# A change to a kernel

A Trainium2 kernel in raw Bass. Each change is traced through the code before it is run; then its result is given, and at the end why.

## The inputs

From the reference program:

~~~python
D_MODEL = 2048
BATCH = 1
SEQ = 256
DEPTH = 1
GRID_W = 64
CTX_LEN = 256
EPS = 1e-6
N_BRANCH = 3
N_MOD = 6
N_HEADS = 16
N_KV_HEADS = 4
HEAD_DIM = 128
GROUP = N_HEADS // N_KV_HEADS
ROPE_PAIRS = HEAD_DIM // 4
ROPE_THETA = 10000.0
Q_BLOCK = 128
Q_WIDTH = N_HEADS * HEAD_DIM
KV_WIDTH = N_KV_HEADS * HEAD_DIM
LRU_WIDTH = D_MODEL
LRU_BLOCKS = 16
LRU_BLOCK = LRU_WIDTH // LRU_BLOCKS
LRU_CONV = 4
LRU_C = 8.0
SC_WIDTH = D_MODEL
SC_CONV = 3
PEER_HEADS = 8
PEER_NKEYS = 128
PEER_EXPERTS = PEER_NKEYS * PEER_NKEYS
PEER_QDIM = 256
PEER_TOPK = 16
PEER_BLOCK = 64
IN_SPLITS = (Q_WIDTH, KV_WIDTH, KV_WIDTH, LRU_WIDTH, LRU_WIDTH, SC_WIDTH, SC_WIDTH, SC_WIDTH, N_BRANCH * D_MODEL)
IN_WIDTH = Q_WIDTH + 2 * KV_WIDTH + 2 * LRU_WIDTH + 3 * SC_WIDTH + N_BRANCH * D_MODEL
kernel_name = 'hybrid_dit_gqa_rglru_shortconv_peer'
~~~

The reference program's inputs, by name, type and shape:

~~~text
x: float32 [1, 256, 2048]
c: float32 [1, 2048]
ctx: float32 [1, 256, 2048]
c_ctx: float32 [2048]
w_mod: float32 [1, 2048, 12288]
b_mod: float32 [1, 12288]
norm_mix: float32 [1, 2048]
norm_ffn: float32 [1, 2048]
w_in: float32 [1, 2048, 19456]
q_norm: float32 [1, 128]
k_norm: float32 [1, 128]
lru_conv_w: float32 [1, 4, 2048]
lru_conv_b: float32 [1, 2048]
lru_wa: float32 [1, 2, 16, 128, 128]
lru_ba: float32 [1, 2, 2048]
lru_wx: float32 [1, 2, 16, 128, 128]
lru_bx: float32 [1, 2, 2048]
lru_lambda: float32 [1, 2, 2048]
sc_conv_w: float32 [1, 3, 2048]
sc_conv_b: float32 [1, 2048]
w_o_attn: float32 [1, 2048, 2048]
w_o_lru: float32 [1, 2048, 2048]
w_o_sc: float32 [1, 2048, 2048]
w_out: float32 [1, 2048, 2048]
peer_wq: float32 [1, 2048, 2048]
peer_k1: float32 [1, 8, 128, 128]
peer_k2: float32 [1, 8, 128, 128]
peer_u: float32 [1, 16384, 2048]
peer_v: float32 [1, 16384, 2048]
~~~

## The kernel

This version passes the check below. Parts that the changes do not touch are left out, as marked.

~~~python
import numpy as np
import concourse.bass as bass
from concourse import mybir
from contextlib import ExitStack
F32 = mybir.dt.float32
F32R = mybir.dt.float32r
U32 = mybir.dt.uint32
ALU = mybir.AluOpType
ACT = mybir.ActivationFunctionType
AX = mybir.AxisListType
P = 128
D = 2048
KT = D // P
T = 256
CW = 256
WIDE = 512
NW = D // WIDE
HK = KT // 2
NCH = D // CW
HEADS, KVH, HD = 16, 4, 128
GRID_W = 64
ROPE_PAIRS = HD // 4
EPS = 1e-6
LRU_TAPS, SC_TAPS = 4, 3
PH, NKEYS, TOPK = 8, 128, 16
EXPERTS = NKEYS * NKEYS
RING = 4
PIECE = HK // 2
SPLITS = 4
# ... lines 30 to 34 left out
MOD_H = 2 * 2 * NCH
LRU0 = MOD_H
# ... lines 37 to 55 left out
class Steps:
    def __init__(self, sem, names, primed=False):
        self.sem, self.names, self.ahead, self.next = sem, list(names), len(names) if primed else 0, 0
        assert len(set(self.names)) == len(self.names)
    def inc(self, name):
        assert self.names[self.next % len(self.names)] == name, (name, self.names[self.next % len(self.names)])
        self.next += 1
        return self.sem, 1
    def at(self, i, name):
        return self.sem, i * len(self.names) + (self.ahead + self.names.index(name) + 1)
ARENA = 212800
def build(nc, a_stream, a_params, a_consts, a_x, a_ctx, a_gates, a_crow, a_wmod, a_bmod, a_gffn, a_keys, a_u, a_v, out):
    ctx = ExitStack()
    with ctx:
# ... lines 70 to 72 left out
        def sem(name):
            return ctx.enter_context(nc.semaphore(name))
        OFF = -(-nc.sbuf_base // 32) * 32
        ctx.enter_context(nc.sbuf_tensor("arena", [P, ARENA // 4 + 8], F32))
        def sb(name, offset, shape, dt=F32):
            size = int(np.prod(shape[1:])) * 4
            assert offset % 32 == 0 and offset + size <= ARENA, (name, offset, size)
            return nc.alloc_sbuf_tensor_at(name, shape, dt, offset=OFF + offset)
        HB = HK * CW * 4
        W = [sb(f"w{s}", s * HB, [P, HK, CW]) for s in range(RING)]
        R_SPLIT = RING * HB
        PB = PIECE * CW * 4
        wh = [sb(f"wh{i}", R_SPLIT + i * PB, [P, PIECE, CW], F32R) for i in range(SPLITS)]
        wl = [sb(f"wl{i}", R_SPLIT + (SPLITS + i) * PB, [P, PIECE, CW], F32R) for i in range(SPLITS)]
# ... lines 87 to 90 left out
        hc, hx = [[both[:, w, i, :, :] for i in (0, 1)] for w in (0, 1)]
        R_BR = 131072
        br = pair("br", R_BR)
        R_Y = 163840
        y = sb("y", R_Y, [P, 2, D])
# ... lines 96 to 99 left out
        R_D = R_C + 1312 + CCW * 4
        ones = sb("ones", R_D, [P, P])
        sT = sb("sT", R_D + 512, [P, KT, 2])
        mcol = sb("mcol", R_D + 640, [P, 2 * KT, 2])
        cof = sb("cof", R_D + 896, [P, 2, 2 * KT])
        tiny = sb("tiny", R_D + 1152, [P, 2])
        def pc(name, i=0, n=1):
            return par[:, PCOLS[name][0] + i:PCOLS[name][0] + i + n]
        ident = con[:, 0:P]
        rotm = con[:, P:2 * P]
        cosT = con[:, 2 * P:2 * P + T]
        sinT = con[:, 2 * P + T:2 * P + 2 * T]
# ... lines 112 to 123 stand in the diff
        ub = sb("ub", o, [P, 2, 2 * T]); o += 4096
        tt_ = sb("tt", o, [P, 2, 2 * T]); o += 4096
        aa = sb("aa", o, [P, 2, 2 * T]); o += 4096
        sq = sb("sq", o, [P, 2, 2 * T]); o += 4096
        iu = sb("iu", o, [P, 2, 2 * T]); o += 4096
        hf = sb("hf", o, [P, 2 * T]); o += 2048
        hb = sb("hb", o, [P, 2 * T]); o += 2048
# ... lines 131 to 156 left out
        st = sb("st", R_D + 3264, [P, 8, 4])
# ... lines 158 to 167 left out
        NU, NV = 4, 8
        U = [sb(f"u{i}", R_HX + 16384 + 8192 * i, [P, D]) for i in range(NU)]
        V = [sb(f"v{i}", at, [P, D]) for i, at in enumerate(
# ... lines 171 to 204 left out
        ps = ctx.enter_context(nc.psum_tensor("ps", [P, 8, 2 * T], F32))
        arrived = [sem(f"arrived{s}") for s in range(RING)]
        piece_used = sem("piece_used")
        hi_done, lo_done = sem("hi_done"), sem("lo_done")
        apart_count = [sem("apart_dve"), sem("apart_pool")]
        par_in, xs_in = sem("par_in"), sem("xs_in")
        wg_in, x2_in, m_in = sem("wg_in"), sem("x2_in"), sem("m_in")
        mr_in = [sem(f"mr_in{i}") for i in range(NM)]
        products_done, m2_in = sem("products_done"), sem("m2_in")
        crow_in, brow_in, m_stored = sem("crow_in"), sem("brow_in"), sem("m_stored")
        rows_in = sem("rows_in")
        keys_in, x2_stored, last_in, stored = sem("keys_in"), sem("x2_stored"), sem("last_in"), sem("stored")
# ... lines 217 to 232 stand in the diff
                   [f"{w}{b}" for w in ("r0_", "i0_", "r1_", "i1_", "t0_", "t1_", "e0_", "e1_", "sq")] + ([] if b else ["gs"])], primed=True)
        VT = Steps(sem("dve_taps"), [f"tap{b}{k}" for b in (0, 1) for k in range(4)], primed=True)
        VL = Steps(sem("dve_lru"), [w for b in (0, 1) for w in [f"{w}{b}" for w in ("iu", "rc", "n1", "n2")] + ([] if b else ["gp", "gx"])
                   + [f"{w}{b}" for w in ("a", "dq", "dr", "sf", "sc", "sx", "hs")] + ([] if b else ["gl"])
                   + [f"{w}{b}" for w in ("ly", "bh", "bl")]], primed=True)
        VZ = Steps(sem("dve_pad"), ["lru", "sc"])
        AO = [Steps(sem(f"act_out{b}"), ["sg"], primed=True) for b in range(3)]
        VO = [Steps(sem(f"dve_out{b}"), ["z"] + ["ya"] * (b > 0), primed=True) for b in range(3)]
# ... lines 241 to 243 left out
        AC = Steps(sem("act_silu"), ["sig"])
# ... lines 245 to 249 left out
        AK = Steps(sem("act_kv"), [f"{w}{h}" for h in range(KVH) for w in ("sq", "rt")])
        PK = Steps(sem("pe_kv"), [f"{w}{h}" for h in range(KVH) for w in ("ss", "rot")])
        SB = (4, 5, 2)
        units = [(c, hh, qt) for c in (0, 1) for hh in (0, 1) for qt in (0, 1)]
        def of_half(name, units_, c):
            return [f"{name}{c}{hh}{qt}" for hh, qt in (divmod(n, 2) for n in units_)]
        PN = Steps(sem("pe_qnorm"), ["ss", "rot"], primed=True)
        AN = Steps(sem("act_qnorm"), ["sq", "rt"], primed=True)
        VN = Steps(sem("dve_qnorm"), ["rc", "qn", "t1", "t2", "qr"], primed=True)
# ... lines 259 to 261 left out
        AQ = Steps(sem("act_q"), [w for c in (0, 1) for w in
                   of_half("ex", (0, 1, 2), c) + of_half("pt", (0,), c) + of_half("ex", (3,), c) + of_half("pt", (1, 2, 3), c)], primed=True)
        two_steps = lambda a, b, n, c: of_half(a, (n,), c) + of_half(b, (n,), c)
        VQ = Steps(sem("dve_q"), [w for c in (0, 1) for w in
                   two_steps("mx", "nm", 0, c) + two_steps("mx", "nm", 1, c) + two_steps("rs", "pn", 0, c)
                   + two_steps("mx", "nm", 2, c) + two_steps("rs", "pn", 1, c) + two_steps("mx", "nm", 3, c)
                   + two_steps("rs", "pn", 2, c) + [f"av{c}0", f"al{c}0"] + two_steps("rs", "pn", 3, c) + [f"av{c}1", f"al{c}1"]],
                   primed=True)
        staged = sem("staged")
        AS = Steps(sem("act_sc"), ["cg0", "cg1"], primed=True)
        VS = Steps(sem("dve_sc"), [w for i in (0, 1) for w in [f"cu{i}"] + [f"k{k}{b}_{i}" for k in range(SC_TAPS) for b in (0, 1)] + [f"{w}{i}" for w in ("bg", "bh", "bl")]], primed=True)
        VW = Steps(sem("dve_wout"), [f"{w}{c}{t}" for c in (0, 1) for t in (0, 1) for w in ("m", "a")], primed=True)
        VF = Steps(sem("dve_ffn"), ["g1", "rc0"] + [f"{w}{t}{half}" for half in (0, 1) for t in (0, 1) for w in ("hm", "ha")] + ["acc0"])
        AF = Steps(sem("act_ffn"), ["ss0", "ss1", "rt"] + [f"hT{k}" for k in range(KT)])
        PF = Steps(sem("pe_ffn"), [f"hT{k}" for k in range(KT)])
        PR = Steps(sem("pe_route"), ["s0", "s1"])
# ... lines 278 to 280 left out
        VR = Steps(sem("dve_route"), [w + f"_{t}" for t in (0, 1) for w in top + ["cand", "ma2", "ia2", "mr2", "mb2", "ib2",
                   "fi", "nm", "hi", "lo", "fp", "o1", "p1", "e1", "o2", "p2", "e2", "idx", "rg", "gt"]])
        AG = Steps(sem("act_gelu"), ["sg0", "sg1"])
        AE = Steps(sem("act_experts"), [f"dg{t}{k}" for t in (0, 1) for k in range(TOPK)], primed=True)
        VE = Steps(sem("dve_experts"), [w for t in (0, 1) for w in [f"d{t}{k}" for k in range(TOPK)]
                   + [f"{w}{t}" for w in ("g1", "g2", "g3", "g4", "w")]], primed=True)
# ... lines 287 to 293 stand in the diff
        def apart(engine):
            engine.sem_inc(apart_count[engine is nc.gpsimd], 1)
        @block.sync
        def _(sp):
            for s in range(RING):
                sp.dma_start(W[s][:, :, :], a_stream[s].rearrange("p (k n) -> p k n", n=CW)).then_inc(arrived[s], 16)
            def load(i, s):
                sp.dma_start(W[s][:, :, :], a_stream[bass.ds(i * RING + s, 1), :, :].rearrange("o p (k n) -> (o p) k n", n=CW))\
                    .then_inc(arrived[s], 16)
            def by_pe(i0, i1):
                with sp.Fori(i0, i1) as i:
# ... lines 305 to 311 stand in the diff
                    load(i, s)
            by_pe(WQ0 // RING + 1, HALVES // RING)
            for t in (0, 1):
                sp.wait_ge(*VX.at(0, f"o{t}"))
                sp.dma_start(out[t], acc[:, t, :]).then_inc(stored, 16)
            sp.wait_ge(stored, 32)
        @block.tensor
        def _(pe):
            for st_ in PRIMED_P:
                pe.sem_inc(st_.sem, st_.ahead)
            mm = nc.tensor.matmul
            def pieces(first, turn, per, p0, n):
                for p in range(p0, p0 + n):
                    pe.wait_ge(lo_done, turn * per + 2 * (first - LRU0) + p + 1)
                    yield (p - p0) * PIECE, wh[p % SPLITS], wl[p % SPLITS]
            def proj(first, turn, p0, outs, moving, per=8, part=range(4)):
                for p in part:
                    (k0, hi, lo), = pieces(first, turn, per, p0 + p, 1)
                    for kk in range(PIECE):
                        k = p * PIECE + kk
                        started = set()
                        for blk in (0, 1):
                            cols = slice(blk * P, (blk + 1) * P)
                            for w, parts in ((hi, (0, 1)), (lo, (0,))):
                                for i, src in enumerate(moving):
                                    bank, c0 = outs(blk, i)
                                    for part_ in parts:
                                        last = mm(ps[:, bank, c0:c0 + T], w[:, kk, cols], src[part_][:, k, :],
                                                  start=(k == 0 and bank not in started), stop=(k == KT - 1), skip_group_check=True)
                                        started.add(bank)
                    last.then_inc(piece_used, 1)
            def proj_both(first, turn, p0, banks, per=8, part=range(4)):
                for p in part:
                    (k0, hi, lo), = pieces(first, turn, per, p0 + p, 1)
                    for kk in range(PIECE):
                        k = p * PIECE + kk
                        for blk in (0, 1):
                            cols = slice(blk * P, (blk + 1) * P)
                            for n, (w, part_) in enumerate(((hi, 0), (hi, 1), (lo, 0))):
                                last = mm(ps[:, banks + blk, :].rearrange("p (s t) -> p s t", s=2), w[:, kk, cols], both[:, :, part_, k, :],
                                          start=(k == 0 and n == 0), stop=(k == KT - 1 and n == 2), skip_group_check=True)
                    last.then_inc(piece_used, 1)
            def tokens(first, turn, per, p0, outs, still):
                for p in range(4):
                    (k0, hi, lo), = pieces(first, turn, per, p0 + p, 1)
                    for kk in range(PIECE):
                        k = p * PIECE + kk
                        for t, (src, tile) in enumerate(still):
                            out_, first_in_bank = outs(t)
                            cols = slice(tile * P, (tile + 1) * P)
                            mm(out_, src[0][:, k, cols], hi[:, kk, :], start=(k == 0 and first_in_bank), stop=False, skip_group_check=True)
                            mm(out_, src[0][:, k, cols], lo[:, kk, :], start=False, stop=False, skip_group_check=True)
                            last = mm(out_, src[1][:, k, cols], hi[:, kk, :], start=False, stop=(k == KT - 1), skip_group_check=True)
                    last.then_inc(piece_used, 1)
            def wide(first, turn, per, p0, bank, src, part=range(8)):
                for p in part:
                    (k0, hi, lo), = pieces(first, turn, per, p0 + p, 1)
                    hi, lo = (x[:, :, :].rearrange("p (k a) n -> p k (a n)", a=2) for x in (hi, lo))
                    for kk in (0, 1):
                        k = 2 * p + kk
                        for t in (0, 1):
                            rows = slice(t * P, (t + 1) * P)
                            mm(ps[:, bank + t, :], src[0][:, k, rows], hi[:, kk, :], start=(k == 0), stop=False)
# ... lines 375 to 410 stand in the diff
                    pe.wait_ge(*(AL.at(j, "e1_0") if b else AL.at(j - 1, "e1_1")))
                    pe.wait_ge(*(VL.at(j, "iu0") if b else VL.at(j - 1, "iu1")))
                    for d in (0, 1):
                        for w in (0, 1):
                            mm(ps[:, 3 + 2 * w + d, :], wg[:, b, 2 * d + w, :], ub[:, b, :], start=True, stop=True)\
                                .then_inc(*PL.inc(f"g{b}{d}{'ri'[w]}"))
                pe.wait_ge(*VL.at(j - 1, "gl"))
                proj(LRU0, j, 4, lambda blk, i: (2, blk * T), (hx,))
                pe.wait_ge(wg_in, j * 16 + 16)
                gate_products(0)
                if more:
                    pe.wait_ge(*AD.at(j, "pad1"))
                    proj_both(LRU0, j, 8, 0)
                gate_products(1)
            with pe.Fori(0, NCH - 1) as j:
                lru_turn(j, True)
            lru_turn(NCH - 1, False)
            def out_turn(n, h0, j, between=None):
                pe.wait_ge(*AO[n].at(j - 1, "sg"))
                wide(h0, j, 16, 0, 0, hx)
                if between is not None:
                    between(j)
                if n == 0:
                    pe.wait_ge(*VL.at(NCH - 1, "bl1"))
                elif n == 1:
                    pe.wait_ge(*VQ.at(KVH - 1, "al11"))
                else:
                    pe.wait_ge(*VS.at(NCH // 2 - 1, "bl1"))
                pe.wait_ge(*VO[n].at(j - 1, "z"))
# ... lines 440 to 443 left out
            def turned_y(j):
                pe.wait_ge(*VO[2].at(j, "ya"))
                if j:
                    pe.wait_ge(*YL.at(j - 1, "l1"))
                for kk in range(4):
                    for t in (0, 1):
                        last = nc.tensor.transpose(ps[:, 4 + kk // 2, (kk % 2 * 2 + t) * P:(kk % 2 * 2 + t + 1) * P],
# ... lines 451 to 493 left out
            def attention_turn(g, more):
                for c in (0, 1):
# ... lines 496 to 503 left out
                    def turned(m):
# ... lines 505 to 508 left out
                        for kt in range(4):
                            last = nc.tensor.transpose(ps[:, 6, kt * P:(kt + 1) * P], pr[:, n % 3, kt * P:(kt + 1) * P], ident)
                        last.then_inc(*PQ.inc(f"t{c}{hh}{qt}"))
                    def weighted(hh):
# ... lines 513 to 515 left out
                        for kt in range(4):
                            last = mm(ps[:, 7, 0:T], vS[:, kt, :], pT[:, hh, kt, :], start=(kt == 0), stop=(kt == 3))
# ... lines 518 to 579 left out
            for k in range(KT):
# ... lines 581 to 584 left out
                for t in (0, 1):
                    last = nc.tensor.transpose(ps[:, 4 + k % 4, t * P:(t + 1) * P], hN[:, t, k * P:(k + 1) * P], ident)
                last.then_inc(*PF.inc(f"hT{k}"))
            pe.wait_ge(*AF.at(0, f"hT{KT - 1}"))
            def route(turn, slot0):
                for q in (0, 1):
                    s = slot0 + q
                    pe.wait_ge(arrived[s], turn * 16 + 16 * (WQ0 // RING + 1))
                    for kk in range(HK):
                        k = q * HK + kk
                        for blk in (0, 1):
                            last = mm(ps[:, 4, blk * T:(blk + 1) * T], W[s][:, kk, blk * P:(blk + 1) * P], hT[:, k, :],
                                      start=(k == 0 and blk == 0), stop=(k == KT - 1), skip_group_check=True)
                    last.then_inc(piece_used, 2)
            def scores(h, first=False):
# ... lines 600 to 603 left out
                for t in (0, 1):
                    for s in (0, 1):
                        last = mm(ps[:, 5 + t, s * NKEYS:(s + 1) * NKEYS], qT[:, s, t * P:(t + 1) * P], keys[:, s, :],
                                  start=(s == 0), stop=True, skip_group_check=True)
                    last.then_inc(*PR.inc(f"s{t}"))
            def experts(h, *tiles):
                for t in tiles:
                    for k in range(TOPK):
# ... lines 612 to 614 left out
                        if k == 0:
                            pe.wait_ge(*(VA.at(h, "ac0") if t else VA.at(h - 1, "ac1")))
                        for b in range(4):
                            last = mm(ps[:, b, :], dg[:, k % 4, :], V[n % NV][:, b * 512:(b + 1) * 512],
                                      start=(k == 0), stop=(k == TOPK - 1))
                        last.then_inc(*PE_.inc(f"v{t}{k}"))
# ... lines 621 to 624 left out
            with pe.Fori(0, PH // 2 - 1) as i:
# ... lines 626 to 633 left out
        def _(act):
            for st_ in PRIMED_A:
                act.sem_inc(st_.sem, st_.ahead)
            fn = nc.scalar.activation
            act.dma_start(par[:, :], a_params).then_inc(par_in, 16)
            act.dma_start(con[:, :], a_consts).then_inc(par_in, 16)
            act.dma_start(xs[:, 0:2, :], a_ctx.rearrange("(t p) d -> p t d", p=P)).then_inc(xs_in, 16)
            act.dma_start(xs[:, 2:4, :], a_x.rearrange("(t p) d -> p t d", p=P)).then_inc(xs_in, 16)
            act.wait_ge(par_in, 32)
# ... lines 643 to 667 stand in the diff
            split(LRU0, 0, 0, 5)
            split(LRU0, 0, 0, 6)
            def pads(j, used):
                act.wait_ge(piece_used, used)
                for b in (0, 1):
                    act.wait_ge(*VT.at(j - 1, f"tap{b}3"))
                    fn(pad[:, b, :, LRU_TAPS // 2:LRU_TAPS // 2 + T], ps[:, b, :].rearrange("p (s t) -> p s t", s=2), ACT.Copy)\
                        .then_inc(*AD.inc(f"pad{b}"))
            pads(0, 2 * LRU0 + 4)
            split(LRU0, 0, 0, 7)
            def lru_turn(j, more):
                def gate_work(b):
                    for d in (0, 1):
                        for w, name in enumerate(("ba", "bx")):
                            act.wait_ge(*PL.at(j, f"g{b}{d}{'ri'[w]}"))
                            fn(ps[:, 3 + 2 * w + d, :], ps[:, 3 + 2 * w + d, :], ACT.Sigmoid,
                               bias=par[:, bass.ds(j * 2 + (PCOLS[name][0] + d * KT + b), 1)]).then_inc(*AL.inc(f"{'ri'[w]}{d}_{b}"))
                    act.wait_ge(*(VL.at(j, "sx0") if b else VL.at(j - 1, "sx1")))
                    act.wait_ge(*AL.at(j, f"i1_{b}"))
                    for d in (0, 1):
                        fn(tt_[:, d, :], ps[:, 3 + d, :], ACT.Tanh, scale=cof[:, 0, bass.ds(j * 2 + (d * KT + b), 1)])\
                            .then_inc(*AL.inc(f"t{d}_{b}"))
                    for d in (0, 1):
                        fn(aa[:, d, :], ps[:, 3 + d, :], ACT.Exp, scale=cof[:, 1, bass.ds(j * 2 + (d * KT + b), 1)])\
                            .then_inc(*AL.inc(f"e{d}_{b}"))
                    act.wait_ge(*AL.at(j, f"t1_{b}"))
                    fn(sq[:, :, :], tt_[:, :, :], ACT.Sqrt, scale=4.0, bias=tiny[:, 0:1]).then_inc(*AL.inc(f"sq{b}"))
                for p in (8, 9, 10):
                    split(LRU0, j, 8, p)
                act.wait_ge(piece_used, j * 8 + (2 * LRU0 + 8))
                act.wait_ge(*VL.at(j - 1, "gl"))
                fn(gp[:, :], ps[:, 2, :], ACT.Square).then_inc(*AL.inc("gq"))
                split(LRU0, j, 8, 11)
                gate_work(0)
                act.wait_ge(*VL.at(j, "gx"))
                fn(gp[:, :], gp[:, :], ACT.Sigmoid, scale=GELU_S).then_inc(*AL.inc("gs"))
# ... lines 704 to 892 left out
            def gates(h, t):
                act.wait_ge(*VR.at(h, f"nm_{t}"))
                fn(gate[:, t, :], ts_[:, :], ACT.Exp, bias=tn[:, 0:1], accum_out=tn[:, 1:2]).then_inc(*AX_.inc(f"ex{t}"))
            def gelus(h, t):
                act.wait_ge(*VE.at(h, f"g3{t}"))
                fn(gw[:, :], gs[:, :], ACT.Sigmoid, scale=GELU_S).then_inc(*AG.inc(f"sg{t}"))
            def diagonals(h, t, routed=None):
                act.wait_ge(*VE.at(h, f"w{t}"))
                for k in range(TOPK):
                    n = t * TOPK + k
                    act.wait_ge(*(PE_.at(h, "v%d%d" % divmod(n - 4, TOPK)) if n >= 4 else PE_.at(h - 1, f"v1{TOPK - 4 + k}")))
                    fn(dg[:, k % 4, :], ident, ACT.Copy, scale=wt[:, t, k:k + 1]).then_inc(*AE.inc(f"dg{t}{k}"))
                    if k == 11 and routed is not None:
                        gates(routed, t)
            def turn(h, more=True, queries_too=True):
# ... lines 908 to 911 left out
                if not more:
                    act.wait_ge(*VE.at(h, "g31"))
# ... lines 914 to 923 left out
            with act.Fori(0, PH - 2) as h:
# ... lines 925 to 928 left out
        def _(dve):
            for st_ in PRIMED_V:
                dve.sem_inc(st_.sem, st_.ahead)
            tt, tsc, stt = nc.vector.tensor_tensor, nc.vector.tensor_scalar, nc.vector.scalar_tensor_tensor
            nc.vector.memset(ones[:, :], 1.0).then_inc(*V0_.inc("ones"))
            nc.vector.memset(tiny[:, 0:1], TINY).then_inc(*V0_.inc("tiny"))
# ... lines 935 to 951 stand in the diff
            tt(lm[1][:, :], lm[0][:, :], lam, ALU.max).then_inc(*V0_.inc("abs"))
            dve.wait_ge(*A0.at(0, "ez"))
            tsc(lm[3][:, :], lm[2][:, :], 2.0, None, ALU.add).then_inc(*V0_.inc("z2"))
            dve.wait_ge(*V0_.at(0, "z2"))
            nc.vector.reciprocal(lm[3][:, :], lm[3][:, :]).then_inc(*V0_.inc("rz"))
            dve.wait_ge(*V0_.at(0, "rz"))
            tt(lm[2][:, :], lm[2][:, :], lm[3][:, :], ALU.mult).then_inc(*V0_.inc("s"))
            dve.wait_ge(*V0_.at(0, "s"))
            tt(lm[3][:, :], lm[2][:, :], lm[2][:, :], ALU.mult).then_inc(*V0_.inc("s2"))
            dve.wait_ge(*V0_.at(0, "s2"))
            tsc(lm[4][:, :], lm[3][:, :], 1.0 / 17, None, ALU.mult).then_inc(*V0_.inc("q0"))
            for i in range(1, 8):
                dve.wait_ge(*V0_.at(0, f"q{i - 1}"))
                stt(lm[4][:, :], lm[4][:, :], 1.0 / (17 - 2 * i), lm[3][:, :], ALU.add, ALU.mult).then_inc(*V0_.inc(f"q{i}"))
            dve.wait_ge(*V0_.at(0, "q7"))
            stt(lm[4][:, :], lm[4][:, :], 1.0, lm[2][:, :], ALU.add, ALU.mult).then_inc(*V0_.inc("s1"))
            tsc(lm[5][:, :], lm[0][:, :], 0.0, None, ALU.max).then_inc(*V0_.inc("mx"))
            dve.wait_ge(*V0_.at(0, "mx"))
            stt(lm[5][:, :], lm[4][:, :], 2.0, lm[5][:, :], ALU.mult, ALU.add).then_inc(*V0_.inc("sp"))
# ... lines 971 to 1007 stand in the diff
                dve.wait_ge(*PL.at(j - 1, f"g{b}1i"))
                dve.wait_ge(*VL.at(j - 1, f"iu{b}"))
                uv = ub[:, b, :].rearrange("p (s t) -> p s t", s=2)
                for k in range(LRU_TAPS):
                    wk = par[:, bass.ds(j * 2 + (PCOLS["lru_w"][0] + k * KT + b), 1)]
                    if k == 0:
                        tsc(uv, pad[:, b, :, 0:T], wk, par[:, bass.ds(j * 2 + (PCOLS["lru_b"][0] + b), 1)],
                            ALU.mult, ALU.add).then_inc(*VT.inc(f"tap{b}0"))
                    else:
                        dve.wait_ge(*VT.at(j, f"tap{b}{k - 1}"))
                        stt(uv, pad[:, b, :, k:k + T], wk, uv, ALU.mult, ALU.add).then_inc(*VT.inc(f"tap{b}{k}"))
            def driven(j, b):
                dve.wait_ge(*AL.at(j, f"i1_{b}"))
                tt(iu[:, :, :], ps[:, 5:7, :], ub[:, b:b + 1, :].to_broadcast([P, 2, 2 * T]), ALU.mult).then_inc(*VL.inc(f"iu{b}"))
            def decays(j, b):
                dve.wait_ge(*AL.at(j, f"e1_{b}"))
                tsc(aa[:, :, :], aa[:, :, :], 1.0, 0.5, ALU.add, ALU.mult).then_inc(*VL.inc(f"rc{b}"))
                dve.wait_ge(*AL.at(j, f"sq{b}"))
                dve.wait_ge(*VL.at(j, f"rc{b}"))
                stt(tt_[:, :, :], tt_[:, :, :], 1.0, aa[:, :, :], ALU.add, ALU.mult).then_inc(*VL.inc(f"n1{b}"))
                dve.wait_ge(*VL.at(j, f"n1{b}"))
                stt(aa[:, :, :], tt_[:, :, :], 2.0, aa[:, :, :], ALU.subtract, ALU.mult).then_inc(*VL.inc(f"n2{b}"))
            def gelu_inner(j):
                dve.wait_ge(*AL.at(j, "gq"))
                tsc(gp[:, :], gp[:, :], GELU_A, 1.0, ALU.mult, ALU.add).then_inc(*VL.inc("gp"))
                dve.wait_ge(*VL.at(j, "gp"))
                tt(gp[:, :], gp[:, :], ps[:, 2, :], ALU.mult).then_inc(*VL.inc("gx"))
            def drives(j, b):
                dve.wait_ge(*VL.at(j, f"n2{b}"))
                tsc(tt_[:, :, :], aa[:, :, :], -2.0, -1.0, ALU.mult, ALU.add).then_inc(*VL.inc(f"a{b}"))
                tt(sq[:, :, :], sq[:, :, :], aa[:, :, :], ALU.mult).then_inc(*VL.inc(f"dq{b}"))
                dve.wait_ge(*VL.at(j, f"dq{b}"))
                tt(iu[:, :, :], iu[:, :, :], sq[:, :, :], ALU.mult).then_inc(*VL.inc(f"dr{b}"))
            def scans(j, b):
                scan = nc.vector.tensor_tensor_scan
                dve.wait_ge(*VL.at(j, f"dr{b}"))
                scan(hf[:, :], tt_[:, 0, :], iu[:, 0, :], 0.0, ALU.mult, ALU.add).then_inc(*VL.inc(f"sf{b}"))
                scan(hb[:, T - 1::-1], tt_[:, 1, T - 1::-1], iu[:, 1, T - 1::-1], 0.0, ALU.mult, ALU.add).then_inc(*VL.inc(f"sc{b}"))
                dve.wait_ge(*VL.at(j, f"sc{b}"))
# ... lines 1047 to 1105 left out
            def y_low(j):
                for b in (0, 1):
                    dve.wait_ge(*AY.at(j, f"h{b}"))
                    rows = slice(4 * j + 2 * b, 4 * j + 2 * b + 2)
# ... lines 1110 to 1233 left out
            for i in range(NCH // 2):
                for w in (0, 1):
# ... lines 1236 to 1261 left out
                    rows = lambda x: x[:, bass.ds(i * 4 + 2 * w, 2), :].rearrange("p b t -> p (b t)")
# ... lines 1263 to 1310 left out
            def route(h, t, odd, used=True):
# ... lines 1312 to 1327 left out
                for s in (0, 1):
                    part = slice(s * NKEYS, (s + 1) * NKEYS)
# ... lines 1330 to 1392 left out
            def add(h, t):
# ... lines 1394 to 1420 left out
        def _(pool):
# ... lines 1422 to 1434 left out
            def rows_v(h, odd, t, k):
# ... lines 1436 to 1438 left out
                nc.gpsimd.indirect_dma_start(out=V[n % NV][:, :], out_offset=None, in_=a_v,
                                             in_offset=bass.IndirectOffsetOnAxis(ap=idx[:, odd, t, k:k + 1], axis=0)).then_inc(v_in[n % NV], 16)
# ... lines 1441 to 1457 left out
            with pool.Fori(0, PH // 2 - 1) as i:
# ... lines 1459 to 1461 left out
def kernel(**inputs):
# ... lines 1463 to 1465 left out
    def cols(v):
        v = v.reshape(-1, KT, P)
        return v.transpose(2, 0, 1).reshape(P, -1)
    def halves(w):
        n = w.shape[1] // CW
        return w.reshape(2, HK, P, n, CW).transpose(3, 0, 2, 1, 4).reshape(2 * n, P, HK * CW)
    def wides(w):
        n = w.shape[1] // WIDE
        return w.reshape(4, 4, P, n, WIDE).transpose(3, 0, 2, 1, 4).reshape(n, 4, P, HK * CW)
    w_mod, w_in = halves(a["w_mod"][0]), halves(a["w_in"][0])
    q, k, v, lx, lg, bg, cg, u, g0, g1, g2 = (int(x) // CW * 2 for x in np.cumsum(
        [0, D, KVH * HD, KVH * HD] + [D] * 7))
    take = lambda at, n=NCH: w_in[at:at + 2 * n].reshape(n, 2, P, HK * CW)
# ... lines 1479 to 1485 stand in the diff
    assert len(stream) == HALVES
    cc = np.stack([cols(a["c"])[:, :], cols(a["c_ctx"])], axis=2).reshape(P, 2 * KT)
    params = np.concatenate([
        cc, cols(a["b_mod"][0, :2 * D]), cols(a["norm_mix"]), a["q_norm"].reshape(P, 1), a["k_norm"].reshape(P, 1),
        cols(a["lru_conv_w"][0]), cols(a["lru_conv_b"]), cols(a["lru_ba"][0]), cols(a["lru_bx"][0]), cols(a["lru_lambda"][0]),
        cols(a["sc_conv_w"][0]), cols(a["sc_conv_b"])], axis=1)
    gates = np.stack([a["lru_wa"][0], a["lru_wx"][0]], axis=1)
    gates = gates.reshape(2, 2, NCH, 2, P, P).transpose(2, 4, 3, 0, 1, 5).reshape(NCH, P, -1)
    keys = np.stack([a["peer_k1"][0], a["peer_k2"][0]], axis=1).transpose(0, 3, 1, 2).reshape(PH, P, 2 * NKEYS)
    inv = (10000.0 ** (-np.arange(ROPE_PAIRS, dtype=np.float32) / ROPE_PAIRS)).astype(np.float32)
    pos = np.arange(T)
    row, col = (pos // GRID_W).astype(np.float32), (pos % GRID_W).astype(np.float32)
    angle = np.concatenate([row[:, None] * inv, row[:, None] * inv, col[:, None] * inv, col[:, None] * inv], axis=1).T
# ... lines 1499 to 1520 left out
~~~

## The check

Each version is built for the chip and then run in the instruction-level simulator with its race detector on. The run must end, and the outputs must be finite and agree with the reference within bounds. A version can fail by a data race, a semaphore race, a deadlock, NaN or inf, wrong values, a read of memory that it has not written, or a refusal by the build. The simulator fills memory that was never written with NaN and refuses most reads of bytes that still belong to an earlier tile.

## Change 1, to the kernel above

~~~diff
--- before.py
+++ after.py
@@ -112,12 +112,14 @@
         iota = con[:, 2 * P + 2 * T:CCW]
         xs = sb("xs", R_BR, [P, 4, D])
         xT = sb("xT", R_Y, [P, KT, 4 * P])
-        junk = sb("junk", R_SPLIT, [P, D])
-        ssq = sb("ssq", R_SPLIT + 8192, [P, 4])
-        rin0 = sb("rin0", R_SPLIT + 8224, [P, 4])
-        sig0 = sb("sig0", R_SPLIT + 8256, [P, 2 * KT])
-        mrow = sb("mrow", R_SPLIT + 16384, [P, 2 * D])
-        lm = [sb(f"lm{i}", R_SPLIT + 8448 + 128 * i, [P, 2 * KT]) for i in range(6)]
+        junk = sb("junk", R_Y, [P, D])
+        R_S = R_Y + KT * 4 * P * 4
+        ssq = sb("ssq", R_S, [P, 4])
+        rin0 = sb("rin0", R_S + 32, [P, 4])
+        sig0 = sb("sig0", R_S + 64, [P, 2 * KT])
+        sS = sb("sS", R_S + 192, [P, KT, 4], F32R)
+        lm = [sb(f"lm{i}", R_S + 448 + 128 * i, [P, 2 * KT]) for i in range(6)]
+        mrow = sb("mrow", R_S + 1216, [P, 2, 2 * CW])
         o = R_Y
         wg = sb("wg", o, [P, 2, 4, P]); o += 4096
         pad = sb("pad", o, [P, 2, 2, T + LRU_TAPS - 1]); o += 4160
@@ -217,16 +219,17 @@
         u_in = [sem(f"u_in{i}") for i in range(NU)]
         v_in = [sem(f"v_in{i}") for i in range(NV)]
         A0 = Steps(sem("act_start"), ["sig", "ez"] + [f"ss{i}" for i in range(4)] + ["rt"])
-        V0_ = Steps(sem("dve_start"), ["ones", "tiny", "eps", "st", "neg", "abs", "z2", "rz", "s", "s2", "q0"]
-                    + [f"q{i}" for i in range(1, 8)] + ["s1", "mx", "sp", "c4", "c8", "rin"] + [f"xn{i}" for i in range(4)]
-                    + [f"xT{k}" for k in range(KT)])
-        PM = Steps(sem("pe_mod"), ["rows"])
-        AH = Steps(sem("act_h"), [f"{w}{k}" for k in range(KT) for w in ("c", "x")])
+        V0_ = Steps(sem("dve_start"), ["ones", "tiny", "eps", "st", "sh", "sl", "neg", "abs", "z2", "rz", "s", "s2", "q0"]
+                    + [f"q{i}" for i in range(1, 8)] + ["s1", "mx", "sp", "c4", "c8", "rin"] + [f"xn{i}" for i in range(4)])
         P0 = Steps(sem("pe_start"), [f"xT{k}" for k in range(KT)])
-        VM = Steps(sem("dve_mod"), ["m0", "m1"], primed=True)
-        LAG = 2
-        VH = Steps(sem("dve_h"), ["col", "b", "sc"] + [w for k in range(KT + LAG) for w in
-                   [f"{w}{k}" for w in "cx" if k < KT] + [f"lo_{w}{k - LAG}" for w in "cx" if k >= LAG]])
+        MODS, MP = MOD_H // 4, 6
+        mod_hi, mod_lo = sem("mod_hi"), sem("mod_lo")
+        xt_copied = [sem("xt_dve"), sem("xt_act")]
+        rows_copied, rows_turned = sem("rows_copied"), sem("rows_turned")
+        VM = Steps(sem("dve_mod"), ["b0", "b1", "s0", "s1"])
+        AH = Steps(sem("act_h"), [f"{v}{w}" for w in "cx" for v in "hv"])
+        VH = Steps(sem("dve_h"), [f"lo_{w}" for w in "cx"])
+        SIDES = (("c", hc, 0, 1), ("x", hx, T, 0))
         PL = Steps(sem("pe_lru"), [f"g{b}{d}{w}" for b in (0, 1) for d in (0, 1) for w in "ri"], primed=True)
         AD = Steps(sem("act_pad"), ["pad0", "pad1"], primed=True)
         AL = Steps(sem("act_lru"), ["gq"] + [w for b in (0, 1) for w in
@@ -287,7 +290,7 @@
         VA = Steps(sem("dve_adds"), ["ac0", "ac1"], primed=True)
         PE_ = Steps(sem("pe_experts"), [f"v{t}{k}" for t in (0, 1) for k in range(TOPK)], primed=True)
         VX = Steps(sem("dve_last"), ["m0", "o0", "m1", "o1"])
-        PRIMED_V = [VM, VT, VL] + VO + [VN, VQ, VS, VW, VE, VA]
+        PRIMED_V = [VT, VL] + VO + [VN, VQ, VS, VW, VE, VA]
         PRIMED_A = [AD, AL] + AO + [AN, AQ, AS, AE]
         PRIMED_P = [PL, PN, PQ, PE_]
         block = ctx.enter_context(nc.Block())
@@ -305,7 +308,13 @@
                     for s in range(RING):
                         sp.wait_ge(piece_used, i * (2 * RING) + 2 * (s - RING + 1))
                         load(i, s)
-            by_pe(1, LRU0 // RING + 1)
+            for i in range(1, LRU0 // RING + 1):
+                for s in range(RING):
+                    if s < RING - 1:
+                        sp.wait_ge(mod_lo, MP * (i - 1) + 2 * (s + 1))
+                    else:
+                        sp.wait_ge(piece_used, 8 * i)
+                    sp.dma_start(W[s][:, :, :], a_stream[i * RING + s].rearrange("p (k n) -> p k n", n=CW)).then_inc(arrived[s], 16)
             with sp.Fori(LRU0 // RING + 1, WQ0 // RING + 1) as i:
                 for s in range(RING):
                     sp.wait_ge(lo_done, i * (2 * RING) + 2 * (s - RING + 1 - LRU0))
@@ -375,36 +384,55 @@
                             mm(ps[:, bank + t, :], src[0][:, k, rows], lo[:, kk, :], start=False, stop=False)
                             last = mm(ps[:, bank + t, :], src[1][:, k, rows], hi[:, kk, :], start=False, stop=(k == KT - 1))
                     last.then_inc(piece_used, 1)
-            def mod_turns(i0, i1):
-                with pe.Fori(i0, i1) as i:
-                    for c in (0, 1):
-                        pe.wait_ge(*VM.at(i - 1, f"m{c}"))
-                        for q in (0, 1):
-                            s = 2 * c + q
-                            pe.wait_ge(arrived[s], i * 16 + 16)
-                            for kk in range(HK):
-                                k = q * HK + kk
-                                last = mm(ps[0:2, c, 0:CW], sT[:, k, :], W[s][:, kk, :], start=(k == 0), stop=(k == KT - 1))
-                            last.then_inc(piece_used, 2)
-            pe.wait_ge(*V0_.at(0, "st"))
-            mod_turns(0, MOD_H // 8)
+            def mod_turn(c):
+                b = 2 * (c % 2)
+                if c >= 2:
+                    pe.wait_ge(rows_copied, 2 * (c - 1))
+                for p in range(MP):
+                    m = MP * c + p
+                    pe.wait_ge(mod_lo, m + 1)
+                    for kk in range(PIECE):
+                        k = p % 4 * PIECE + kk
+                        mm(ps[0:4, b + p // 4, 0:CW], sS[:, k, 0:4], wh[m % SPLITS][:, kk, :], start=(k == 0), stop=False, skip_group_check=True)
+                        last = mm(ps[0:2, b + p // 4, 0:CW], sS[:, k, 0:2], wl[m % SPLITS][:, kk, :], start=False,
+                                  stop=(k == KT - 1), skip_group_check=True)
+                    last.then_inc(piece_used, 1)
+                pe.wait_ge(arrived[RING - 1], 16 * (c + 1))
+                for kk in range(HK):
+                    last = mm(ps[0:2, b + 1, 0:CW], sT[:, HK + kk, :], W[RING - 1][:, kk, :], start=False, stop=(kk == HK - 1), skip_group_check=True)
+                last.then_inc(piece_used, 2)
+            def rows_turn(c):
+                pe.wait_ge(rows_copied, 2 * (c + 1))
+                if c:
+                    pe.wait_ge(*VM.at(c - 1, "s0"))
+                for i in range(4):
+                    last = nc.tensor.transpose(ps[:, 4, 4 * i:4 * i + 4], mrow[0:4, c % 2, i * P:(i + 1) * P], ident[0:4, 0:4])
+                last.then_inc(rows_turned, 1)
+            def first_piece(p):
+                pe.wait_ge(*VH.at((p + 1) * PIECE - 1, "lo_x"))
+                proj_both(LRU0, 0, 0, 0, part=(p,))
+            pe.wait_ge(*V0_.at(0, "sl"))
+            for c in range(3):
+                mod_turn(c)
             pe.wait_ge(par_in, 32)
             for k in range(KT):
                 if k == 0:
                     pe.wait_ge(*V0_.at(0, "xn3"))
                 if k >= 4:
-                    pe.wait_ge(*V0_.at(0, f"xT{k - 4}"))
+                    pe.wait_ge(xt_copied[k % 2], (k - 4) // 2 + 1)
                 for t in range(4):
                     last = nc.tensor.transpose(ps[:, 4 + k % 4, t * P:(t + 1) * P], xs[:, t, k * P:(k + 1) * P], ident)
                 last.then_inc(*P0.inc(f"xT{k}"))
-            mod_turns(MOD_H // 8, MOD_H // 4)
-            pe.wait_ge(*VM.at(MOD_H // 4 - 1, "m1"))
-            for i in range(2 * KT):
-                last = nc.tensor.transpose(ps[:, 2, 2 * i:2 * i + 2], mrow[0:2, i * P:(i + 1) * P], ident[0:2, 0:2])
-            last.then_inc(*PM.inc("rows"))
-            for p in range(4):
-                pe.wait_ge(*VH.at(0, f"lo_x{(p + 1) * PIECE - 1}"))
-                proj_both(LRU0, 0, 0, 0, part=(p,))
+            pe.wait_ge(xt_copied[0], KT // 2)
+            rows_turn(0)
+            rows_turn(1)
+            for c in range(3, MODS):
+                mod_turn(c)
+                rows_turn(c - 1)
+            first_piece(0)
+            rows_turn(MODS - 1)
+            for p in range(1, 4):
+                first_piece(p)
             def lru_turn(j, more):
                 def gate_products(b):
                     pe.wait_ge(*VT.at(j, f"tap{b}3"))
@@ -643,25 +671,55 @@
             fn(sig0[:, :], pc("c", 0, 2 * KT), ACT.Sigmoid).then_inc(*A0.inc("sig"))
             act.wait_ge(*V0_.at(0, "abs"))
             fn(lm[2][:, :], lm[1][:, :], ACT.Exp, scale=-1.0).then_inc(*A0.inc("ez"))
+            def mod_split(m):
+                c, p = divmod(m, MP)
+                act.wait_ge(arrived[p // 2], 16 * (c + 1))
+                if m >= SPLITS:
+                    act.wait_ge(piece_used, 8 * ((m - SPLITS) // MP) + (m - SPLITS) % MP + 1)
+                fn(wh[m % SPLITS][:, :, :], W[p // 2][:, p % 2 * PIECE:(p % 2 + 1) * PIECE, :], ACT.Copy).then_inc(mod_hi, 1)
+            def tiles(c):
+                act.wait_ge(*VM.at(c, "s1"))
+                for k in (2 * c, 2 * c + 1):
+                    for w, to, at, v in SIDES:
+                        x, scale, bias = xT[:, k, at:at + T], mcol[:, KT + k, v:v + 1], mcol[:, k, v:v + 1]
+                        fn(to[0][:, k, :], x, ACT.Identity, scale=scale, bias=bias).then_inc(*AH.inc("h" + w))
+                        act.wait_ge(*AH.at(k, "h" + w))
+                        fn(x, x, ACT.Identity, scale=scale, bias=bias).then_inc(*AH.inc("v" + w))
+            for m in range(4):
+                mod_split(m)
             act.wait_ge(xs_in, 32)
             for i in range(4):
                 if i:
                     act.wait_ge(*A0.at(0, f"ss{i - 1}"))
                 fn(junk[:, :], xs[:, i, :], ACT.Square, accum_out=ssq[:, i:i + 1]).then_inc(*A0.inc(f"ss{i}"))
+                mod_split(4 + 2 * i)
+                mod_split(5 + 2 * i)
             act.wait_ge(*A0.at(0, "ss3"))
             act.wait_ge(*V0_.at(0, "eps"))
             fn(rin0[:, :], ssq[:, :], ACT.Sqrt, scale=1.0 / D, bias=tiny[:, 1:2]).then_inc(*A0.inc("rt"))
+            for m in range(12, 3 * MP):
+                mod_split(m)
+            for k in range(1, KT, 2):
+                act.wait_ge(*P0.at(0, f"xT{k}"))
+                fn(xT[:, k, :], ps[:, 4 + k % 4, :], ACT.Copy).then_inc(xt_copied[1], 1)
             def split(first, turn, per, p, slots=None):
                 s, q = (p // 2) % RING, p % 2
                 act.wait_ge(arrived[s], turn * (per * 2) + 16 * ((first + p // 2) // RING + 1))
                 act.wait_ge(piece_used, turn * per + (2 * first + p - SPLITS + 1))
                 fn(wh[p % SPLITS][:, :, :], W[s][:, q * PIECE:(q + 1) * PIECE, :], ACT.Copy).then_inc(hi_done, 1)
-            for k in range(KT):
-                for w, to, at in (("c", hc, 0), ("x", hx, T)):
-                    act.wait_ge(*VH.at(0, f"{w}{k}"))
-                    if k % PIECE == 0 and w == "c":
-                        split(LRU0, 0, 0, k // PIECE)
-                    fn(to[0][:, k, :], xT[:, k, at:at + T], ACT.Copy).then_inc(*AH.inc(f"{w}{k}"))
+            for c in range(3, MODS):
+                for p in range(3):
+                    mod_split(MP * c + p)
+                for i in {3: (0,), 4: (1, 2)}.get(c, (c - 2,)):
+                    tiles(i)
+                for p in range(3, 6):
+                    mod_split(MP * c + p)
+            tiles(MODS - 2)
+            split(LRU0, 0, 0, 0)
+            split(LRU0, 0, 0, 1)
+            split(LRU0, 0, 0, 2)
+            tiles(MODS - 1)
+            split(LRU0, 0, 0, 3)
             act.wait_ge(*VZ.at(0, "lru"))
             act.dma_start(wg[:, :, :, :], a_gates[0].rearrange("p (b g n) -> p b g n", b=2, g=4)).then_inc(wg_in, 16)
             split(LRU0, 0, 0, AHEAD - 1)
@@ -935,17 +993,45 @@
             nc.vector.memset(tiny[:, 1:2], EPS).then_inc(*V0_.inc("eps"))
             dve.wait_ge(*A0.at(0, "sig"))
             tt(sT[:, :, :].rearrange("p k v -> p (k v)"), sig0[:, :], pc("c", 0, 2 * KT), ALU.mult).then_inc(*V0_.inc("st"))
+            dve.wait_ge(*V0_.at(0, "st"))
             def low(first, turn, per, p):
                 s, q = (p // 2) % RING, p % 2
                 dve.wait_ge(hi_done, turn * per + (2 * (first - LRU0) + p + 1))
                 tt(wl[p % SPLITS][:, :, :], W[s][:, q * PIECE:(q + 1) * PIECE, :], wh[p % SPLITS][:, :, :].bitcast(F32), ALU.subtract)\
                     .then_inc(lo_done, 1)
-            def mod_rows(i0, i1):
-                with dve.Fori(i0, i1) as i:
-                    for c in (0, 1):
-                        dve.wait_ge(piece_used, i * 8 + (4 * c + 4))
-                        nc.vector.tensor_copy(mrow[0:2, bass.ds(i * (2 * CW) + c * CW, CW)], ps[0:2, c, 0:CW]).then_inc(*VM.inc(f"m{c}"))
-            mod_rows(0, MOD_H // 8 - 1)
+            def mod_low(m):
+                c, p = divmod(m, MP)
+                dve.wait_ge(mod_hi, m + 1)
+                tt(wl[m % SPLITS][:, :, :], W[p // 2][:, p % 2 * PIECE:(p % 2 + 1) * PIECE, :], wh[m % SPLITS][:, :, :].bitcast(F32), ALU.subtract)\
+                    .then_inc(mod_lo, 1)
+            def mod_rows(c):
+                if c >= 2:
+                    dve.wait_ge(rows_turned, c - 1)
+                for b in (0, 1):
+                    dve.wait_ge(piece_used, 8 * c + (8 if b else 4))
+                    nc.vector.tensor_copy(mrow[0:4, c % 2, b * CW:(b + 1) * CW], ps[0:4, 2 * (c % 2) + b, 0:CW]).then_inc(rows_copied, 1)
+            def mod_cols(c):
+                dve.wait_ge(rows_turned, c + 1)
+                got = ps[:, 4, 0:16].rearrange("p (b v) -> p b v", v=4)
+                shift, scale = mcol[:, 2 * c:2 * c + 2, :], mcol[:, KT + 2 * c:KT + 2 * c + 2, :]
+                wide_ = lambda x: x.unsqueeze(2).to_broadcast([P, 2, 2])
+                tt(shift, got[:, 0:2, 0:2], wide_(pc("b_mod", 2 * c, 2)), ALU.add).then_inc(*VM.inc("b0"))
+                stt(scale, got[:, 2:4, 0:2], 1.0, wide_(pc("b_mod", KT + 2 * c, 2)), ALU.add, ALU.add).then_inc(*VM.inc("b1"))
+                dve.wait_ge(*VM.at(c, "b1"))
+                both_ = mcol.rearrange("p (h b) v -> p h b v", h=2)[:, :, 2 * c:2 * c + 2, :]
+                tt(both_, both_, ps[:, 4, 0:16].rearrange("p (h b v) -> p h b v", h=2, v=4)[:, :, :, 2:4], ALU.add).then_inc(*VM.inc("s0"))
+                dve.wait_ge(*VM.at(c, "s0"))
+                tt(scale, scale, wide_(pc("norm_mix", 2 * c, 2)), ALU.mult).then_inc(*VM.inc("s1"))
+            def tile_lows(c):
+                for k in (2 * c, 2 * c + 1):
+                    for w, to, at, v in SIDES:
+                        dve.wait_ge(*AH.at(k, "v" + w))
+                        tt(to[1][:, k, :], xT[:, k, at:at + T], to[0][:, k, :].bitcast(F32), ALU.subtract).then_inc(*VH.inc("lo_" + w))
+            nc.vector.tensor_copy(sS[:, :, 0:2], sT[:, :, :]).then_inc(*V0_.inc("sh"))
+            dve.wait_ge(*V0_.at(0, "sh"))
+            tt(sS[:, :, 2:4], sT[:, :, :], sS[:, :, 0:2].bitcast(F32), ALU.subtract).then_inc(*V0_.inc("sl"))
+            for m in range(MP):
+                mod_low(m)
             lam = pc("lam", 0, 2 * KT)
             tsc(lm[0][:, :], lam, -1.0, None, ALU.mult).then_inc(*V0_.inc("neg"))
             dve.wait_ge(*V0_.at(0, "neg"))
@@ -971,37 +1057,44 @@
             dve.wait_ge(*V0_.at(0, "sp"))
             tsc(cof[:, 0, :], lm[5][:, :], 4.0, None, ALU.mult).then_inc(*V0_.inc("c4"))
             tsc(cof[:, 1, :], lm[5][:, :], -8.0, None, ALU.mult).then_inc(*V0_.inc("c8"))
+            mod_rows(0)
+            for m in range(MP, 2 * MP):
+                mod_low(m)
             dve.wait_ge(*A0.at(0, "rt"))
             nc.vector.reciprocal(rin0[:, :], rin0[:, :]).then_inc(*V0_.inc("rin"))
             dve.wait_ge(*V0_.at(0, "rin"))
             for i in range(4):
                 tsc(xs[:, i, :], xs[:, i, :], rin0[:, i:i + 1], None, ALU.mult).then_inc(*V0_.inc(f"xn{i}"))
-            mod_rows(MOD_H // 8 - 1, MOD_H // 8)
-            for k in range(KT):
+                mod_low(2 * MP + i)
+            mod_rows(1)
+            for m in range(2 * MP + 4, 3 * MP):
+                mod_low(m)
+            for k in range(0, KT, 2):
                 dve.wait_ge(*P0.at(0, f"xT{k}"))
-                nc.vector.tensor_copy(xT[:, k, :], ps[:, 4 + k % 4, :]).then_inc(*V0_.inc(f"xT{k}"))
-            mod_rows(MOD_H // 8, MOD_H // 4)
-            dve.wait_ge(*PM.at(0, "rows"))
-            nc.vector.tensor_copy(mcol[:, :, :], ps[:, 2, 0:4 * KT].rearrange("p (b v) -> p b v", v=2)).then_inc(*VH.inc("col"))
-            dve.wait_ge(*VH.at(0, "col"))
-            tt(mcol[:, :, :], mcol[:, :, :], pc("b_mod", 0, 2 * KT).unsqueeze(2).to_broadcast([P, 2 * KT, 2]), ALU.add).then_inc(*VH.inc("b"))
-            dve.wait_ge(*VH.at(0, "b"))
-            stt(mcol[:, KT:2 * KT, :], mcol[:, KT:2 * KT, :], 1.0, pc("norm_mix", 0, KT).unsqueeze(2).to_broadcast([P, KT, 2]),
-                ALU.add, ALU.mult).then_inc(*VH.inc("sc"))
-            dve.wait_ge(*VH.at(0, "sc"))
-            for k in range(KT + LAG):
-                if k < KT:
-                    tsc(xT[:, k, 0:T], xT[:, k, 0:T], mcol[:, KT + k, 1:2], mcol[:, k, 1:2], ALU.mult, ALU.add).then_inc(*VH.inc(f"c{k}"))
-                    tsc(xT[:, k, T:2 * T], xT[:, k, T:2 * T], mcol[:, KT + k, 0:1], mcol[:, k, 0:1], ALU.mult, ALU.add)\
-                        .then_inc(*VH.inc(f"x{k}"))
-                if k >= LAG:
-                    i = k - LAG
-                    for w, to, at in (("c", hc, 0), ("x", hx, T)):
-                        dve.wait_ge(*AH.at(0, f"{w}{i}"))
-                        tt(to[1][:, i, :], xT[:, i, at:at + T], to[0][:, i, :].bitcast(F32), ALU.subtract).then_inc(*VH.inc(f"lo_{w}{i}"))
-                if k < KT and k % PIECE == PIECE - 1:
-                    low(LRU0, 0, 0, k // PIECE)
-            dve.wait_ge(*VH.at(0, f"lo_x{KT - 1}"))
+                nc.vector.tensor_copy(xT[:, k, :], ps[:, 4 + k % 4, :]).then_inc(xt_copied[0], 1)
+            mod_cols(0)
+            mod_cols(1)
+            mod_rows(2)
+            for c in range(3, MODS):
+                for p in range(3):
+                    mod_low(MP * c + p)
+                if c >= 3:
+                    mod_cols(c - 1) if c > 3 else None
+                for p in range(3, 6):
+                    mod_low(MP * c + p)
+                if c == 3:
+                    mod_cols(2)
+                for i in {3: (0,), 4: (1, 2)}.get(c, (c - 2,)):
+                    tile_lows(i)
+                mod_rows(c)
+            low(LRU0, 0, 0, 0)
+            tile_lows(MODS - 2)
+            mod_cols(MODS - 1)
+            low(LRU0, 0, 0, 1)
+            low(LRU0, 0, 0, 2)
+            tile_lows(MODS - 1)
+            low(LRU0, 0, 0, 3)
+            dve.wait_ge(*VH.at(KT - 1, "lo_x"))
             nc.vector.memset(pad[:, :, :, :], 0.0).then_inc(*VZ.inc("lru"))
             def taps(j, b):
                 dve.wait_ge(*AD.at(j, f"pad{b}"))
@@ -1479,7 +1572,7 @@
     out_of = lambda gate, w: np.concatenate([wides(a["w_in"][0][:, gate * CW // 2:gate * CW // 2 + D]), wides(w[0])], axis=1).reshape(-1, P, HK * CW)
     mix = lambda *parts: np.stack(parts, axis=1).reshape(-1, P, HK * CW)
     stream = np.concatenate([
-        w_mod[:MOD_H], mix(take(lx), take(lg)), out_of(g1, a["w_o_lru"]),
+        mix(w_mod[:MOD_H // 2].reshape(NCH, 2, P, HK * CW), w_mod[MOD_H // 2:MOD_H].reshape(NCH, 2, P, HK * CW)), mix(take(lx), take(lg)), out_of(g1, a["w_o_lru"]),
         w_in[k:k + 4], w_in[v:v + 4], w_in[q:q + 2 * NCH], out_of(g0, a["w_o_attn"]),
         mix(take(cg), take(u), take(bg)), out_of(g2, a["w_o_sc"]),
         wides(a["w_out"][0]).reshape(-1, P, HK * CW), halves(a["peer_wq"][0])])
~~~

### Trace

1. Hunks in order.
 - Buffers: `junk` moves to R_Y. `ssq`, `rin0`, `sig0`, new `sS` (F32R), `lm` and a smaller two-slot `mrow` move behind `xT`.
 - Semaphores: `V0_` gains `sh`, `sl` and loses the `xT` names. `VM`, `AH`, `VH` are redefined. `mod_hi`, `mod_lo`, `xt_copied`, `rows_copied`, `rows_turned` are new. VM leaves `PRIMED_V`.
 - SP: static loads for i = 1..8, gated by `mod_lo` or `piece_used`.
 - PE: `mod_turn` (banks 0-3), `rows_turn` (bank 4), `first_piece`.
 - ACT: `mod_split`, `tiles`, odd `xT` copies, reordered first LRU splits.
 - DVE: `mod_low`, `mod_rows`, `mod_cols`, `tile_lows`, reordered start.
 - Host: the modulation stream is interleaved with `mix`.

2. Buffers. R_SPLIT = 4 x 8192 = 32768 and R_Y = 163840. `xT` is 32768 bytes, so R_S = 196608. The offsets 0, 32, 64, 192, 448 and 1216 are multiples of 32. `sS` takes 256 bytes, 192 to 448; `lm` takes 6 x 128, to 1216; `mrow` takes 4096, to 201920. R_C is in lines left out, so that boundary cannot be summed.
 `junk` covers `xT` for k = 0..3. Could a Square overwrite a copied `xT`? The copies follow `P0`, which follows `xn3`, then `rin`, `rt` and `ss3`. The last Square is therefore complete, and this closes.

3. Host stream. `w_mod[:16]` and `w_mod[16:32]`, each shaped (8, 2, P, 2048), are stacked on axis 1. Turn c gets shift half 0, shift half 1, scale half 0, scale half 1 in slots 0..3. This matches pieces 0-3 as shift, 4-5 as the first scale half, and fp32 `W[RING - 1]` as k = 8..15. Agrees.

4. SP. For s = 0 and i = 1 it waits `mod_lo` >= 2, both lows from W[0]; for i = 8, s = 2 it waits 42 + 6 = 48, the last low of turn 7. PE does not read slots 0-2 directly in these turns. Slot 3 waits `piece_used` 8 * i, and a turn adds 6 + 2 = 8. Eight turns add 64 = 2 * LRU0, as the later waits expect. The first dynamic wait, i = 9, s = 0, is 72 - 70 = 2 on `lo_done`. Agrees.

5. Split slots. For m = 4, `mod_split` waits `piece_used` >= 1, so PE has used piece 0. PE waited on `mod_lo`, so the low read `wh[0]` earlier. For m = 10: 8 * 1 + 0 + 1 = 9, the first piece of turn 1. The reuse is ordered.

6. PSUM. Turn c uses banks 0,1 or 2,3. `mod_rows` reads the first bank at 8c + 4 and the second at 8c + 8; PE is then on another bank. For c = 2 PE waits `rows_copied` 2. Bank 4 is reused by `rows_turn(0)` after `xt_copied[0]` 8, and by turn c after `VM` s0 of c - 1, the last PSUM read in `mod_cols`. The rows of `sl` times `wh` land on partitions 2-3 and are added in `s0`. The Trainium skill's page on PSUM says `first_mm` clears bits over the bank and the written quadrants; each bank has one start, at k = 0. Sound.

7. Step names. `AH` is hc, vc, hx, vx and `tiles` increments in that order; `VH` alternates lo_c, lo_x. `V0_` begins ones, tiny, eps, st, sh, sl, neg, abs, so `at(0, "abs")` is a wait for 8.

8. Start-up order, ACT against DVE. ACT runs `fn(sig0...)`, then `act.wait_ge(*V0_.at(0, "abs"))`, then the `ez` Exp, and only then `for m in range(4): mod_split(m)`. DVE runs ones, tiny, eps, waits `sig`, then st, sh, sl, then `for m in range(MP): mod_low(m)`, and only after that `neg` and `abs`.
 Does anything let `mod_low(0)` through first? It waits `dve.wait_ge(mod_hi, m + 1)`, that is 1. The only increment of `mod_hi` printed is the `.then_inc(mod_hi, 1)` in `mod_split`, on ACT.

9. Run by hand. After `sl`, `V0_` stands at 6. DVE sits at `mod_hi` >= 1. ACT issues `sig`, which DVE needed and has, and sits at `V0_` >= 8. The missing two counts are `neg` and `abs`, both DVE instructions placed behind the first `mod_low`. ACT cannot reach `mod_split(0)`; DVE cannot reach `neg`.
 Could the wait be passed out of order? The Trainium skill's page on PSUM says the ScalarE and VectorE queues are strict FIFO, and its page on the big picture gives each engine its own instruction stream with semaphores as the only link. Nothing moves `neg` ahead.
 Could a priming increment help? `V0_` is not primed, and neither `V0_` nor `mod_hi` belongs to a PRIMED list. The cycle holds.

10. Dependents. PE passes `sl` and stops in `mod_turn(0)` at `mod_lo` >= 1, which DVE never gives. SP stops at `mod_lo` >= 2 for i = 1. ACT's earlier DMAs complete but release nobody.

11. Remaining places, briefly. If the start passed, `mod_cols(7)` would wait `rows_turned` 8, given by PE after `first_piece(0)`, which needs lo_x of k = 3 from `tile_lows(1)` and `low(LRU0, 0, 0, 0)`. DVE issues those earlier, so there is no second cycle there. The late `wg` load waits VZ `lru`, which follows all reads of `xT`.

12. Weighing. The slot, bank and address work closes. The ACT and DVE start-up cycle depends on no timing and is met on every schedule, before any output or any race on the new buffers. A build refusal over the omitted R_C layout or a matmul operand rule would come sooner, but no printed line shows one. The forecast is a deadlock between `act.wait_ge(*V0_.at(0, "abs"))` and the first `mod_low`.

Verdict before the run: it deadlocks (chance of passing: 2 in 100).

### Result

The version deadlocked.

~~~text
DeadlockException: Deadlock detected!
simulate(): machine quiescent with 59 timeline(s) still parked — deadlock:
  core 0 I-11993: parked on SemWait { wait: SyncWait { sync_type: semaphore, id: 178, ant_name: Some("dve_q"), wait_mode: sem_ge_imm, wait_value: Some(200), wait_reg: None }, receive_overhead_ns: 8 }
  core 0 I-182: parked on SemWait { wait: SyncWait { sync_type: semaphore, id: 143, ant_name: Some("mod_lo"), wait_mode: sem_ge_imm, wait_value: Some(2), wait_reg: None }, receive_overhead_ns: 0 }
  core 0 I-354: parked on SemWait { wait: SyncWait { sync_type: semaphore, id: 143, ant_name: Some("mod_lo"), wait_mode: sem_ge_imm, wait_value: Some(1), wait_reg: None }, receive_overhead_ns: 29 }
~~~

## Trying a fix

Step 9 found this cycle: I-354 is PE at `mod_lo` 1, I-182 SP at 2; `dve_q` 200 is likely downstream. The same slip recurs at c = 4: `mod_cols(3)` needs `rows_turned` 4, behind `mod_turn(4)` at `mod_lo` 30, while DVE has given 27. Both DVE orders need mending.

~~~diff
--- before.py
+++ after.py
@@ -1031,10 +1031,10 @@
             dve.wait_ge(*V0_.at(0, "sh"))
             tt(sS[:, :, 2:4], sT[:, :, :], sS[:, :, 0:2].bitcast(F32), ALU.subtract).then_inc(*V0_.inc("sl"))
-            for m in range(MP):
-                mod_low(m)
             lam = pc("lam", 0, 2 * KT)
             tsc(lm[0][:, :], lam, -1.0, None, ALU.mult).then_inc(*V0_.inc("neg"))
             dve.wait_ge(*V0_.at(0, "neg"))
             tt(lm[1][:, :], lm[0][:, :], lam, ALU.max).then_inc(*V0_.inc("abs"))
+            for m in range(MP):
+                mod_low(m)
             dve.wait_ge(*A0.at(0, "ez"))
             tsc(lm[3][:, :], lm[2][:, :], 2.0, None, ALU.add).then_inc(*V0_.inc("z2"))
@@ -1079,10 +1079,7 @@
                 for p in range(3):
                     mod_low(MP * c + p)
-                if c >= 3:
-                    mod_cols(c - 1) if c > 3 else None
                 for p in range(3, 6):
                     mod_low(MP * c + p)
-                if c == 3:
-                    mod_cols(2)
+                mod_cols(c - 1)
                 for i in {3: (0,), 4: (1, 2)}.get(c, (c - 2,)):
                     tile_lows(i)
~~~

`abs` now precedes the first low, so ACT reaches `ez` and the splits. Each `mod_cols(c - 1)` follows all six lows of turn c, so PE can finish that turn and `rows_turn(c - 1)`; ACT's `tiles` need only columns from earlier turns. Name order and counts are unchanged. Remaining risks are the left-out `R_C` boundary, the partition 2-3 accumulation groups that end without a stop, and a race first reached now. Chance of passing: 82 in 100.

The patched version passed the check.

The pass confirms that no wait in the patched version is unsatisfiable and that the steps without a stop and the left-out `R_C` boundary do no harm here; it was not run on a chip. The patch cures both cycles, giving up columns between the third and fourth low. "Both DVE orders need mending" is too strong: ACT's start, or PE's `rows_turn(c - 1)`, could move instead. In the second cycle PE would park at `mod_lo` 28; 30 is what the whole of `mod_turn(4)` needs. Neither half was run alone, and no message showed the second cycle.

## Why change 1 failed

The rule is in the code and in the Trainium skill: each engine runs its own in-order stream, tied to the others only by semaphores, so an increment that stands behind a wait for a later result of its own waiter never comes. Before the change DVE had the wait for `sig` and the `piece_used` waits of `mod_rows(0, MOD_H // 8 - 1)` in front of `neg` and `abs`. PE met the latter straight from the loaded weights, with no ACT split in between, so nothing in front of `abs` needed ACT beyond `sig`, and the `abs` wait was safe.

The trace missed a second cycle, which the same rule decides. PE's loop calls `mod_turn(c)` and then `rows_turn(c - 1)`, so the turned rows come only after all six lows of turn c. A `mod_cols(c - 1)` placed between those lows therefore waits for a result that needs the lows behind it. The start-up cycle hid it, so no run showed it alone. At c = 3 the call already stood after the sixth low. A chip would hang too; the skill's page on hangs names unsatisfiable waits.

The trace in hindsight. The forecast was right. Steps 8 and 9 decided it, and step 10's two `mod_lo` values, 1 and 2, are what the message prints. Step 10's "ACT's earlier DMAs complete but release nobody" holds only of the engines parked in the cycle: the two `par_in` loads had released ACT's own `act.wait_ge(par_in, 32)` ahead of `sig`. Step 11 checked only `mod_cols(7)` and passed over the second cycle at c = 4, where `mod_cols(3)` stands before lows 27 to 29. Step 2 left the `R_C` boundary open on left-out lines, and step 12 doubted the build; the first run shows that the build went through, and the patched version passed with the same offsets.

To carry over. When a change adds or moves producer and consumer steps on engines that wait on each other, list each engine's waits and increments in issue order. Check that no increment stands behind a wait whose result, directly or through other engines, comes only after a wait for that increment; then repeat for each turn of the loop.
